# A change to a kernel

A Trainium2 kernel in Tile. Each change is traced through the code before it is run; then its result is given, and at the end why.

## The inputs

From the reference program:

~~~python
D_MODEL = 1024
BATCH = 1
SEQ = 1024
DEPTH = 2
HEAD_DIM = 64
RWKV_DIM = D_MODEL // 2
RWKV_HEADS = RWKV_DIM // HEAD_DIM
ATT_Q_HEADS = (D_MODEL - RWKV_DIM) // HEAD_DIM
ATT_KV_HEADS = 2
ATT_GROUP = ATT_Q_HEADS // ATT_KV_HEADS
ATT_DIM = ATT_Q_HEADS * HEAD_DIM
KV_DIM = ATT_KV_HEADS * HEAD_DIM
LORA_W = 64
LORA_A = 64
LORA_G = 128
SHIFT_DIM = 3 * RWKV_DIM + LORA_W + LORA_A + LORA_G
IN_DIM = SHIFT_DIM + ATT_DIM + 2 * KV_DIM
WINDOW = 128
BLOCK = 128
CONV_WIDTH = 31
D_FF = 4 * D_MODEL
RMS_EPS = 1e-6
LN_EPS = 1e-5
GN_EPS = 64e-5
N_EVEN = (DEPTH + 1) // 2
N_ODD = DEPTH // 2
kernel_name = 'hybrid_rwkv7_swa_sink_conformer_conv'
_first_inputs = setup_inputs
_narrow_inputs = setup_inputs
~~~

The reference program's inputs, by name, type and shape:

~~~text
x: float32 [1, 1024, 1024]
norm_mix_g: float32 [2, 1024]
norm_ffn_g: float32 [2, 1024]
final_norm_g: float32 [1024]
hy_w_in: float32 [1, 1024, 2560]
hy_mu: float32 [1, 1792]
hy_w0: float32 [1, 512]
hy_w_up: float32 [1, 64, 512]
hy_a0: float32 [1, 512]
hy_a_up: float32 [1, 64, 512]
hy_g_up: float32 [1, 128, 512]
hy_k_k: float32 [1, 8, 64]
hy_k_a: float32 [1, 8, 64]
hy_r_k: float32 [1, 8, 64]
hy_gn_g: float32 [1, 8, 64]
hy_gn_b: float32 [1, 8, 64]
hy_sinks: float32 [1, 8]
hy_w_out: float32 [1, 1024, 1024]
cv_pw1_w: float32 [1, 1024, 2048]
cv_pw1_b: float32 [1, 2048]
cv_dw_w: float32 [1, 31, 1024]
cv_dw_b: float32 [1, 1024]
cv_ln_g: float32 [1, 1024]
cv_ln_b: float32 [1, 1024]
cv_pw2_w: float32 [1, 1024, 1024]
cv_pw2_b: float32 [1, 1024]
mlp_w1: float32 [2, 1024, 4096]
mlp_w2: float32 [2, 4096, 1024]
~~~

## The kernel

This version passes the check below. Parts that the changes do not touch are left out, as marked.

~~~python
import math
from contextlib import ExitStack
import concourse.bass as bass
import concourse.tile as tile
from concourse import mybir
from concourse.masks import make_identity
from concourse._compat import with_exitstack
F32 = mybir.dt.float32
F32R = mybir.dt.float32r
I32 = mybir.dt.int32
AF = mybir.ActivationFunctionType
ALU = mybir.AluOpType
AX = mybir.AxisListType
PSUM = bass.MemoryType.PSUM
DRAM = bass.MemoryType.DRAM
P = 128
D = 1024
S = 1024
H = 512
NK = D // P
# ... lines 21 to 26 stand in the diff
        self.nlo = 0
        self.open = []
    def pool(self, name, bufs=1, space=None, side=None):
        kw = {}
        if space is not None:
            kw["space"] = space
        if side is not None:
            kw["side"] = side
        cm = self.tc.tile_pool(name=name, bufs=bufs, **kw)
        pool = cm.__enter__()
        self.open.append(cm)
        return cm, pool
    def close(self, cm=None):
        if cm is None:
            cm = self.open[-1]
        self.open.remove(cm)
        cm.__exit__(None, None, None)
# ... lines 44 to 50 stand in the diff
        nc.vector.memset(ones, 1.0)
        blk = self.blk = cp.tile([P, P], F32, name="blk")
        nc.vector.memset(blk, 0.0)
        nc.vector.memset(blk[0:64, 0:64], 1.0)
        nc.vector.memset(blk[64:128, 64:128], 1.0)
        eps = self.eps = cp.tile([P, 4], F32, name="eps")
        nc.vector.memset(eps[:, 0:1], 1e-6)
# ... lines 58 to 67 stand in the diff
            nc.gpsimd.affine_select(out=m2[sl, 0, :], in_=m2[sl, 0, :], pattern=[[1, 64]],
# ... lines 69 to 75 stand in the diff
            c0 = 32 * (b % 2)
            nc.gpsimd.memset(lv[sl, 0, c0 + 16:c0 + 32], 1.0)
            nc.gpsimd.affine_select(out=lv[sl, 0, c0 + 16:c0 + 32], in_=lv[sl, 0, c0 + 16:c0 + 32],
                                    pattern=[[0, 16]], compare_op=ALU.is_ge, fill=0.0, base=15,
# ... lines 80 to 86 stand in the diff
            c0 = 2 * (b % 2)
            nc.gpsimd.memset(bd[sl, c0:c0 + 2], 1.0)
            nc.gpsimd.affine_select(out=bd[sl, c0:c0 + 1], in_=bd[sl, c0:c0 + 1], pattern=[[0, 1]],
# ... lines 90 to 100 stand in the diff
                                fill=1e30, base=128, channel_multiplier=1)
        nc.gpsimd.affine_select(out=rel, in_=rel, pattern=[[1, 256]], compare_op=ALU.is_gt,
                                fill=1e30, base=0, channel_multiplier=-1)
        rows = []
        self.col = {}
        def add(name, ap, n):
            rows.append((name, ap, n))
        for i in range(2):
            add(f"nm{i}", A["norm_mix_g"][i].rearrange("(n p) -> n p", p=P), 8)
            add(f"nf{i}", A["norm_ffn_g"][i].rearrange("(n p) -> n p", p=P), 8)
        add("mu", A["hy_mu"][0].rearrange("(n p) -> n p", p=P), 14)
        add("w0", A["hy_w0"][0].rearrange("(n p) -> n p", p=P), 4)
        add("a0", A["hy_a0"][0].rearrange("(n p) -> n p", p=P), 4)
# ... lines 114 to 130 left out
        par = self.par = cp.tile([P, sum(g[1] for g in groups)], F32, name="par")
        off = 0
        cm, tp = self.pool("ptmp", bufs=2, side="right")
        cm2, pp = self.pool("ppsum", bufs=2, space=PSUM)
        for g, n in groups:
# ... lines 136 to 138 left out
            while i < len(g):
                name, ap, m = g[i]
                self.col[name] = off + o
                if name.startswith("dw"):
# ... lines 143 to 148 left out
                    nc.scalar.dma_start(out=t[o:o + 8 * cnt, :],
                                        in_=A["cv_dw_w"][0, j0:j0 + cnt].rearrange("j (n p) -> (j n) p", p=P))
# ... lines 151 to 157 left out
            nc.tensor.transpose(out=ps[:, 0:n], in_=t[0:n, :], identity=ident[0:n, 0:n])
            nc.vector.tensor_copy(out=par[:, off:off + n], in_=ps[:, 0:n])
            off += n
        self.close(cm2)
        self.close(cm)
        omu = self.omu = cp.tile([P, 14], F32, name="omu")
# ... lines 164 to 183 stand in the diff
    def lo(self, out, x, hi, dve=None):
        self.nlo += 1
        eng = self.nc.gpsimd if (self.nlo % 3 == 0 if dve is None else not dve) else self.nc.vector
# ... lines 187 to 197 stand in the diff
        mm = self.nc.tensor.matmul
        mm(ps, lhsT=whi, rhs=xhi, start=start, stop=False)
        mm(ps, lhsT=whi, rhs=xlo, start=False, stop=False)
        mm(ps, lhsT=wlo, rhs=xhi, start=False, stop=stop)
    def mmps(self):
# ... lines 203 to 280 stand in the diff
        return his, los
    def w_in_tile(self, hf, j, hs):
        his, los = hs
        w = self.A["hy_w_in"][0].rearrange("(k p) n -> p k n", p=P)
        whi, wlo = self.weight(w[:, :, j * P:(j + 1) * P], NK, P)
        ps = self.mmps()
# ... lines 287 to 293 stand in the diff
        if hf == 0:
            nc.vector.memset(t[:, 0:1], 0.0)
# ... lines 296 to 302 stand in the diff
        nc = self.nc
        mm = nc.tensor.matmul
        tt = nc.vector.tensor_tensor
        gtt = nc.gpsimd.tensor_tensor
        stt = nc.vector.scalar_tensor_tensor
        act = nc.scalar.activation
        scps = lambda: self.scps(ptag)
        V3 = lambda t: t.rearrange("p (c t) -> p c t", t=64)
        def T(tag, shape=(P, H), dt=F32):
            return sset.tile(list(shape), dt, name=tag, tag=tag)
        cs = slice(p * P, (p + 1) * P)
        ps_w = scps()
# ... lines 315 to 320 stand in the diff
        act(out=tD, in_=k, func=AF.Square, scale=self.pv("kk", p))
        ps_s = scps()
        mm(ps_s, lhsT=self.blk, rhs=tD, start=True, stop=True)
# ... lines 324 to 326 left out
        stt(out=tD, in0=k, scalar=self.pv("kk", p), in1=tD, op0=ALU.mult, op1=ALU.mult)
        nc.vector.tensor_tensor_scan(out=tA, data0=self.rst, data1=tA, initial=0.0, op0=ALU.mult, op1=ALU.add)
        act(out=tB, in_=tA, func=AF.Exp, scale=-CDEC)
        act(out=tA, in_=tA, func=AF.Exp, scale=CDEC)
        pl = T("pl", (P, 8))
        nc.vector.tensor_copy(out=pl, in_=V3(tB)[:, :, 63])
        ar = T("ar", (P, 8, 2, 64))
        stt(out=ar[:, :, 0, 1:64], in0=V3(tD)[:, :, 1:64], scalar=-1.0, in1=V3(tB)[:, :, 0:63], op0=ALU.mult, op1=ALU.mult)
        nc.vector.tensor_scalar(out=ar[:, :, 0, 0:1], in0=V3(tD)[:, :, 0:1], scalar1=-1.0, scalar2=None, op0=ALU.mult)
        tt(out=ar[:, :, 1, :], in0=V3(r), in1=V3(tB), op=ALU.mult)
        act(out=tE, in_=tC, func=AF.Identity, scale=self.pv("ka", p), bias=self.oka[:, p:p + 1])
        tt(out=tE, in0=tE, in1=k, op=ALU.mult)
        gtt(out=tC, in0=tC, in1=tD, op=ALU.mult)
        stt(out=r, in0=r, scalar=self.pv("rk", p), in1=tE, op0=ALU.mult, op1=ALU.mult)
        ps_b = scps()
        mm(ps_b, lhsT=self.blk, rhs=r, start=True, stop=True)
        tt(out=r, in0=ps_b, in1=v, op=ALU.mult)
        bon = r
        tt(out=tF, in0=tC, in1=tA, op=ALU.mult)
        gtt(out=tG, in0=tE, in1=tA, op=ALU.mult)
        plb = pl.rearrange("p (c o) -> p c o", o=1).to_broadcast([P, 8, 64])
        gtt(out=V3(tC), in0=V3(tF), in1=plb, op=ALU.mult)
        gtt(out=V3(tE), in0=V3(tG), in1=plb, op=ALU.mult)
# ... lines 350 to 361 left out
        for src, low, qq in ((tG, ak, aq), (tF, ab, bq)):
            for hp in range(2):
                hs = slice(64 * hp, 64 * hp + 64)
                ps = scps()
                for u in range(4):
                    for q in range(2):
                        c = 2 * u + q
                        mm(ps[64 * q:64 * q + 64, u * P:(u + 1) * P], lhsT=src[hs, c * 64:(c + 1) * 64],
                           rhs=ar[hs, c, :, :], start=(u == 0), stop=(u == 3), skip_group_check=True)
                psv = ps.rearrange("p (u x t) -> p u x t", x=2, t=64)
                for x, dst in ((0, low), (1, qq)):
                    tt(out=dst[:, :, hp, :], in0=psv[:, :, x, :],
                       in1=self.m2[:, x:x + 1, :].to_broadcast([P, 4, 64]), op=ALU.mult)
        gps = scps()
        gv = U4(gps)
        for u in range(4):
            for h in range(2):
                for q in range(2):
                    qs = slice(64 * q, 64 * q + 64)
                    mm(gv[qs, u, h, :], lhsT=ak[qs, u, h, :], rhs=vt[qs, u, h, :], start=(u == 0 and h == 0),
                       stop=(u == 3 and h == 1), skip_group_check=True)
        gz = tG
# ... lines 384 to 397 stand in the diff
        j3 = xj.rearrange("g (i c) -> g i c", c=16)
        for j in range(15):
            n, m = 15 - j, j + 1
            tt(out=j3[:, 0:n, 0:m], in0=a3[:, j, j + 1:16].unsqueeze(2).to_broadcast([64, n, m]),
               in1=x3[:, j:j + 1, 0:m].to_broadcast([64, n, m]), op=ALU.mult)
            tt(out=x3[:, j + 1:16, 0:m], in0=x3[:, j + 1:16, 0:m], in1=j3[:, 0:n, 0:m], op=ALU.add)
        nc.vector.tensor_copy(out=xt.rearrange("g (c i) -> g c i", i=16), in_=xi.rearrange("g (i c) -> g c i", c=16))
        ws = []
        for nm, src in (("x", xi), ("t", xt)):
# ... lines 407 to 424 left out
        def prod(lt, rt):
            ps = scps()
            pv = ps.rearrange("p (g t) -> p g t", t=64)
# ... lines 428 to 434 left out
        nc.scalar.copy(out=Z, in_=prod(A16, X))
        px, pt = prod(XT, Z), prod(Z, XT)
        tt(out=X, in0=px, in1=X, op=ALU.add)
        tt(out=XT, in0=pt, in1=XT, op=ALU.add)
        Z = tB
        nc.scalar.copy(out=Z, in_=prod(A32, X))
        tt(out=XT, in0=prod(Z, XT), in1=XT, op=ALU.add)
# ... lines 442 to 450 left out
        for c in range(8):
            u, q = c // 2, c % 2
            qs = slice(64 * q, 64 * q + 64)
            for hp in range(2):
                hs = slice(64 * hp, 64 * hp + 64)
# ... lines 456 to 464 left out
            for hp in range(2):
                hs = slice(64 * hp, 64 * hp + 64)
# ... lines 467 to 472 left out
        for hp in range(2):
            hs = slice(64 * hp, 64 * hp + 64)
# ... lines 475 to 480 left out
        ps = scps()
        pv = U4(ps)
        for u in range(4):
            for h in range(2):
                for q in range(2):
                    qs = slice(64 * q, 64 * q + 64)
                    first, last_ = (u == 0 and h == 0), (u == 3 and h == 1)
                    mm(pv[qs, u, h, :], lhsT=bq[qs, u, h, :], rhs=u4[qs, u, h, :], start=first, stop=False, skip_group_check=True)
                    mm(pv[qs, u, h, :], lhsT=aq[qs, u, h, :], rhs=vt[qs, u, h, :], start=False, stop=last_, skip_group_check=True)
        y, ysq = tB, tD
        tt(out=y, in0=ps, in1=tC, op=ALU.add)
        y3, yq3 = (t.rearrange("p (g t) -> p g t", t=64) for t in (y, ysq))
        m8 = T("m8", (P, 3, 8))
        nc.vector.tensor_reduce(out=m8[:, 0, :], in_=y3, axis=AX.X, op=ALU.add)
        nc.vector.tensor_scalar(out=m8[:, 0, :], in0=m8[:, 0, :], scalar1=1.0 / 64, scalar2=None, op0=ALU.mult)
        tt(out=y3, in0=y3, in1=m8[:, 0, :].unsqueeze(2).to_broadcast([P, 8, 64]), op=ALU.subtract)
        act(out=ysq, in_=y, func=AF.Square)
        nc.vector.tensor_reduce(out=m8[:, 1, :], in_=yq3, axis=AX.X, op=ALU.add)
# ... lines 499 to 512 stand in the diff
        kv = i // 2
        for u in range(4):
            b = 4 * hf + u
            lo = 128 if b == 0 else 0
            n = 256 - lo
            sc = self.tap.tile([P, 2, 256], F32, name="asc", tag="asc")
            ms = self.tap.tile([P, 5, 2], F32, name="ams", tag="ams")
            for h in range(2):
                hs = slice(64 * h, 64 * h + 64)
                ps = self.scps("at")
                nc.tensor.matmul(ps[:, 0:n], lhsT=qf[hs, u * P:(u + 1) * P],
                                 rhs=self.kd[kv][hs, u * P + lo:u * P + 256], start=True, stop=True)
# ... lines 525 to 530 left out
            for h in range(2):
                act(out=sc[:, h, lo:256], in_=sc[:, h, lo:256], func=AF.Exp, scale=0.125, bias=ms[:, 1, h:h + 1],
                    accum_out=ms[:, 2, h:h + 1])
# ... lines 534 to 540 left out
            ps = self.scps("at")
            kbs = range(1, 2) if b == 0 else range(2)
            for h in range(2):
                for kb in kbs:
                    o = (2 * h + kb) * P
                    nc.tensor.transpose(out=ps[:, o:o + P], in_=sc[:, h, kb * P:(kb + 1) * P], identity=self.ident)
            pt = self.tap.tile([P, 2, 256], F32, name="apt", tag="apt")
            nc.scalar.copy(out=pt[:, :, lo:256], in_=ps.rearrange("p (h k) -> p h k", h=2)[:, :, lo:256])
            out = self.scps("at")
            for h in range(2):
                hs = slice(64 * h, 64 * h + 64)
                for kb in kbs:
                    nc.tensor.matmul(out[hs, 0:P], lhsT=self.vd[:, u + kb, kv * 64:kv * 64 + 64],
                                     rhs=pt[:, h, kb * P:(kb + 1) * P], start=(kb == kbs[0]), stop=(kb == 1),
                                     skip_group_check=True)
            nc.vector.tensor_copy(out=mi[:, u * P:(u + 1) * P], in_=out[:, 0:P])
# ... lines 557 to 572 stand in the diff
            for i in range(2):
                nc.gpsimd.tensor_copy(out=kd[i][:, 0:128], in_=self.kcar[:, i, :])
        self.kd = kd
        for i in range(2):
            own, oth = slice(64 * i, 64 * i + 64), slice(64 * (1 - i), 64 * (1 - i) + 64)
            nc.scalar.copy(out=kd[i][own, 128:640], in_=ps[own, :])
            nc.sync.dma_start(out=kd[i][oth, 128:640], in_=kd[i][own, 128:640])
# ... lines 580 to 586 stand in the diff
            nc.gpsimd.tensor_copy(out=vd[:, 0, :], in_=self.vcar)
        self.vd = vd
        pst = self.scps("at")
        for u in range(4):
            nc.tensor.transpose(out=pst[:, u * P:(u + 1) * P], in_=vf[:, u * P:(u + 1) * P], identity=self.ident)
# ... lines 592 to 614 stand in the diff
        w = self.A["hy_w_out"][0].rearrange("(k p) n -> p k n", p=P)
        for c in range(NK):
            whi, wlo = self.weight(w[:, :, c * P:(c + 1) * P], NK, P)
            ps = self.mmps()
            for k in range(NK):
# ... lines 620 to 647 stand in the diff
                    for hh, (xs, _) in zip(hid, halves):
                        ps = self.mmps()
                        for k in range(4):
                            self.mm3(ps, whi[:, k, o * P:(o + 1) * P], wlo[:, k, o * P:(o + 1) * P], hh[0][k], hh[1][k],
# ... lines 652 to 657 stand in the diff
        w = self.A["cv_pw1_w"][0].rearrange("(k p) n -> p k n", p=P)
        for c in range(NK):
            whi, wlo = self.weight(w[:, :, (NK + c) * P:(NK + c + 1) * P], NK, P)
# ... lines 661 to 667 stand in the diff
            for k in range(NK):
                self.mm3(ps, whi[:, k, :], wlo[:, k, :], his[k], los[k], k == 0, k == NK - 1)
            u = us[c]
            if hf == 0:
                nc.gpsimd.memset(u[:, 0:NTAP - 1], 0.0)
            nc.vector.scalar_tensor_tensor(out=u[:, NTAP - 1:], in0=ps, scalar=self.pv("b1", c), in1=t, op0=ALU.add, op1=ALU.mult)
    def conv(self, us, accs):
        nc = self.nc
        for c in range(NK):
            u, acc = us[c], accs[c]
            nc.vector.tensor_scalar(out=acc, in0=u[:, 0:H], scalar1=self.pv("dw0", c), scalar2=self.pv("db", c),
                                    op0=ALU.mult, op1=ALU.add)
# ... lines 680 to 701 stand in the diff
            ps = self.mmps()
            for k in range(NK):
                self.mm3(ps, whi[:, k, :], wlo[:, k, :], his[k], los[k], k == 0, k == NK - 1)
            nc.vector.scalar_tensor_tensor(out=xs[c], in0=ps, scalar=self.pv("b2", c), in1=xs[c], op0=ALU.add, op1=ALU.add)
    def final(self, hf, xs):
        nc = self.nc
        gb = self.gfin
        for u in range(4):
            halves = []
            ss = self.tp.tile([P, 6], F32, name="fss", tag="fss", bufs=2)
            for h in range(2):
# ... lines 713 to 725 stand in the diff
            r0 = hf * H + u * P
# ... lines 727 to 785 stand in the diff
_INS = ['x', 'norm_mix_g', 'norm_ffn_g', 'final_norm_g', 'hy_w_in', 'hy_mu', 'hy_w0', 'hy_w_up', 'hy_a0', 'hy_a_up',
        'hy_g_up', 'hy_k_k', 'hy_k_a', 'hy_r_k', 'hy_gn_g', 'hy_gn_b', 'hy_sinks', 'hy_w_out', 'cv_pw1_w', 'cv_pw1_b',
        'cv_dw_w', 'cv_dw_b', 'cv_ln_g', 'cv_ln_b', 'cv_pw2_w', 'cv_pw2_b', 'mlp_w1', 'mlp_w2']
_OUTS = [((1, 1024, 1024), 'float32')]
def kernel(**inputs):
# ... lines 791 to 801 left out
    shape, dtype = _OUTS[0]
# ... lines 803 to 808 left out
~~~

## The check

Each version is built for the chip and then run in the instruction-level simulator with its race detector on. The run must end, and the outputs must be finite and agree with the reference within bounds. A version can fail by a data race, a semaphore race, a deadlock, NaN or inf, wrong values, a read of memory that it has not written, or a refusal by the build. The simulator fills memory that was never written with NaN and refuses most reads of bytes that still belong to an earlier tile. Tile gives a tile its slot at its first write; tiles of one tag take their slots in the order in which the code first writes them, while other ready work may be reordered; a deadlock over slots is found when the kernel is built. The race detector takes semaphore waits and drains, with what follows from them, as order. Queue order serves between TensorE's matmuls and transposes, except in the row-tile case below; on another engine it does not order a compute instruction's write after an earlier compute instruction's read, whatever the distance. It also counts as data races, when nothing orders them, two engines on one PSUM bank and 32-partition quadrant, reads included; two matmuls from different row tiles of one tiling mode into one bank and quadrant; and two Pool instructions in which different Q7 cores both read or both write the same 16 partitions, the cores being counted from each operand's start partition. A wait on an engine's compute instruction covers its earlier compute instructions. Most reads of SBUF or PSUM bytes last written under another tensor's name are refused, padding included.

## Change 1, to the kernel above

~~~diff
--- before.py
+++ after.py
@@ -21,6 +21,13 @@
 DFF = 4096
 CDEC = math.exp(-0.5)
 NTAP = 31
+class Ring:
+    def __init__(self, slots):
+        self.slots, self.i = slots, 0
+    def tile(self, shape, dt, name):
+        pool, tag = self.slots[self.i % len(self.slots)]
+        self.i += 1
+        return pool.tile(shape, dt, name=name, tag=tag, bufs=1)
 class Net:
     def __init__(self, ctx, tc, A, out):
         self.ctx, self.tc, self.nc, self.A, self.out = ctx, tc, tc.nc, A, out
@@ -44,7 +51,8 @@
     def constants(self):
         nc, A = self.nc, self.A
         _, cp = self.pool("const", side="left")
-        self.cp = cp
+        _, self.mip = self.pool("mi", bufs=8, side="right")
+        self.cma, ca = self.pool("consta", side="right")
         ident = self.ident = cp.tile([P, P], F32, name="ident")
         make_identity(nc, ident)
         ones = self.ones = cp.tile([P, P], F32, name="ones")
@@ -58,10 +66,10 @@
         nc.vector.memset(eps[:, 1:2], 1e-5)
         nc.vector.memset(eps[:, 2:3], 64e-5)
         nc.vector.memset(eps[:, 3:4], 0.0)
-        rst = self.rst = cp.tile([P, H], F32, name="rst")
+        rst = self.rst = ca.tile([P, H], F32, name="rst")
         nc.vector.memset(rst, 1.0)
         nc.vector.memset(rst.rearrange("p (c t) -> p c t", t=64)[:, :, 0:1], 0.0)
-        m2 = self.m2 = cp.tile([P, 2, 64], F32, name="m2")
+        m2 = self.m2 = ca.tile([P, 2, 64], F32, name="m2")
         nc.gpsimd.memset(m2, 1.0)
         for q in range(2):
             sl = slice(64 * q, 64 * q + 64)
@@ -69,7 +77,7 @@
                                     compare_op=ALU.is_gt, fill=0.0, base=0, channel_multiplier=-1)
             nc.gpsimd.affine_select(out=m2[sl, 1, :], in_=m2[sl, 1, :], pattern=[[1, 64]],
                                     compare_op=ALU.is_ge, fill=0.0, base=0, channel_multiplier=-1)
-        lv = self.lv = cp.tile([P, 2, 64], F32, name="lv")
+        lv = self.lv = ca.tile([P, 2, 64], F32, name="lv")
         nc.gpsimd.memset(lv, 0.0)
         for b in range(4):
             sl = slice(32 * b, 32 * b + 32)
@@ -80,7 +88,7 @@
                                     channel_multiplier=-1)
             if b % 2 == 0:
                 nc.gpsimd.memset(lv[sl, 1, 32:64], 1.0)
-        bd = self.bd = cp.tile([P, 4], F32, name="bd")
+        bd = self.bd = ca.tile([P, 4], F32, name="bd")
         nc.gpsimd.memset(bd, 0.0)
         for b in range(4):
             sl = slice(32 * b, 32 * b + 32)
@@ -90,11 +98,11 @@
                                     compare_op=ALU.is_ge, fill=0.0, base=15, channel_multiplier=-1)
             nc.gpsimd.affine_select(out=bd[sl, c0 + 1:c0 + 2], in_=bd[sl, c0 + 1:c0 + 2], pattern=[[0, 1]],
                                     compare_op=ALU.is_ge, fill=0.0, base=-16, channel_multiplier=1)
-        e16 = self.e16 = cp.tile([64, 256], F32, name="e16")
+        e16 = self.e16 = ca.tile([64, 256], F32, name="e16")
         nc.gpsimd.memset(e16, 1.0)
         nc.gpsimd.affine_select(out=e16, in_=e16, pattern=[[1, 16], [-1, 16]], compare_op=ALU.is_equal,
                                 fill=0.0, base=0, channel_multiplier=0)
-        rel = self.rel = cp.tile([P, 256], F32, name="rel")
+        rel = self.rel = ca.tile([P, 256], F32, name="rel")
         nc.gpsimd.iota(rel, pattern=[[-1, 256]], base=128, channel_multiplier=1,
                        allow_small_or_imprecise_dtypes=True)
         nc.gpsimd.affine_select(out=rel, in_=rel, pattern=[[-1, 256]], compare_op=ALU.is_ge,
@@ -164,20 +172,20 @@
         nc.vector.tensor_scalar(out=omu, in0=self.pv("mu", 0, 14), scalar1=-1.0, scalar2=1.0, op0=ALU.mult, op1=ALU.add)
         oka = self.oka = cp.tile([P, 4], F32, name="oka")
         nc.vector.tensor_scalar(out=oka, in0=self.pv("ka", 0, 4), scalar1=-1.0, scalar2=1.0, op0=ALU.mult, op1=ALU.add)
-        self.wa = cp.tile([P, 512], F32, name="wa")
+        self.wa = ca.tile([P, 512], F32, name="wa")
         nc.scalar.dma_start(out=self.wa[0:64, :], in_=A["hy_w_up"][0])
         nc.scalar.dma_start(out=self.wa[64:128, :], in_=A["hy_a_up"][0])
-        self.gup = cp.tile([P, 512], F32, name="gup")
+        self.gup = ca.tile([P, 512], F32, name="gup")
         nc.scalar.dma_start(out=self.gup, in_=A["hy_g_up"][0])
-        snk = cp.tile([P, 8], F32, name="snk")
+        snk = ca.tile([P, 8], F32, name="snk")
         nc.scalar.dma_start(out=snk, in_=A["hy_sinks"][0:1, :].to_broadcast([P, 8]))
-        self.snk8 = cp.tile([P, 8], F32, name="snk8")
+        self.snk8 = ca.tile([P, 8], F32, name="snk8")
         nc.vector.tensor_scalar(out=self.snk8, in0=snk, scalar1=8.0, scalar2=None, op0=ALU.mult)
         self.snk = snk
-        self.scar = cp.tile([P, 4, 64], F32, name="scar")
-        self.kcar = cp.tile([P, 2, P], F32, name="kcar")
-        self.vcar = cp.tile([P, P], F32, name="vcar")
-        self.carry = cp.tile([P, 14], F32, name="carry")
+        self.scar = ca.tile([P, 4, 64], F32, name="scar")
+        self.kcar = ca.tile([P, 2, P], F32, name="kcar")
+        self.vcar = ca.tile([P, P], F32, name="vcar")
+        self.carry = ca.tile([P, 14], F32, name="carry")
     def pv(self, name, i, n=1):
         c = self.col[name] + i
         return self.par[:, c:c + n]
@@ -187,11 +195,11 @@
         eng.tensor_tensor(out=out, in0=x, in1=hi.bitcast(F32), op=ALU.subtract)
     def weight(self, ap, a, b):
         nc = self.nc
-        raw = self.wp.tile([P, a, b], F32, name="wraw", tag="wraw", bufs=2)
+        raw = self.wraw.tile([P, a, b], F32, "wraw")
         nc.sync.dma_start(out=raw, in_=ap)
-        hi = self.wp.tile([P, a, b], F32R, name="whi", tag="whi", bufs=2)
+        hi = self.whi.tile([P, a, b], F32R, "whi")
         nc.scalar.copy(out=hi, in_=raw)
-        lo = self.wp.tile([P, a, b], F32R, name="wlo", tag="wlo", bufs=2)
+        lo = self.wlo.tile([P, a, b], F32R, "wlo")
         self.lo(lo, raw, hi)
         return hi, lo
     def mm3(self, ps, whi, wlo, xhi, xlo, start, stop):
@@ -203,78 +211,87 @@
         return self.mp.tile([P, H], F32, name="mm", tag="mm")
     def scps(self, tag):
         return self.sp.tile([P, H], F32, name=tag, tag=tag)
-    def hpair(self):
-        hh = self.hp.tile([P, NK, H], F32R, name="hh", tag="hh")
-        hl = self.hp.tile([P, NK, H], F32R, name="hl", tag="hl")
+    def hpair(self, w):
+        pool = self.hp[w]
+        hh = pool.tile([P, NK, H], F32R, name="hh", tag="hh")
+        hl = pool.tile([P, NK, H], F32R, name="hl", tag="hl")
         self.hcur = hh, hl
         return [hh[:, c, :] for c in range(NK)], [hl[:, c, :] for c in range(NK)]
-    def load_x(self, hf, u, pool, bufs=2):
+    def load_x(self, hf, u, pool, bufs=2, eng=None):
         t = pool.tile([P, D], F32, name="xrow", tag="xrow", bufs=bufs)
         r0 = hf * H + u * P
-        self.nc.sync.dma_start(out=t, in_=self.A["x"][0, r0:r0 + P, :])
+        (eng or self.nc.scalar).dma_start(out=t, in_=self.A["x"][0, r0:r0 + P, :])
         return t
-    def norm_first(self, hf):
-        nc = self.nc
-        his, los = self.hpair()
+    def norm_first(self, hf, xr, nb):
+        nc = self.nc
+        his, los = self.hpair(0)
         hh, hl = self.hcur
         for u in range(4):
-            t = self.load_x(hf, u, self.xr)
-            ss = self.xr.tile([P, 4], F32, name="xss", tag="xss", bufs=2)
+            t = self.load_x(hf, u, xr, nb, nc.sync if hf == 0 else nc.scalar)
+            ss = xr.tile([P, 4], F32, name="xss", tag="xss", bufs=2)
             for g in range(2):
-                ps = self.scps("at")
-                nc.scalar.activation(out=ps, in_=t[:, g * H:(g + 1) * H], func=AF.Square, accum_out=ss[:, g:g + 1])
+                y = xr.tile([P, H], F32, name="xq", tag="xy", bufs=nb)
+                nc.scalar.activation(out=y, in_=t[:, g * H:(g + 1) * H], func=AF.Square, accum_out=ss[:, g:g + 1])
             nc.vector.tensor_tensor(out=ss[:, 2:3], in0=ss[:, 0:1], in1=ss[:, 1:2], op=ALU.add)
             nc.scalar.activation(out=ss[:, 2:3], in_=ss[:, 2:3], func=AF.Sqrt, bias=self.eps[:, 0:1], scale=1.0 / D)
             nc.vector.reciprocal(out=ss[:, 3:4], in_=ss[:, 2:3])
-            nc.vector.scalar_tensor_tensor(out=t, in0=t, scalar=ss[:, 3:4], in1=self.gfirst, op0=ALU.mult, op1=ALU.mult)
+            nc.vector.tensor_scalar(out=t, in0=t, scalar1=ss[:, 3:4], scalar2=None, op0=ALU.mult)
             for g in range(2):
-                ps = self.scps("at")
+                ps = self.mmps()
                 for c in range(4):
                     nc.tensor.transpose(out=ps[:, c * P:(c + 1) * P], in_=t[:, (4 * g + c) * P:(4 * g + c + 1) * P],
                                         identity=self.ident)
-                pv = ps.rearrange("p (c t) -> p c t", c=4)
+                y = xr.tile([P, 4, P], F32, name="xy", tag="xy", bufs=nb)
+                nc.vector.tensor_tensor(out=y, in0=ps.rearrange("p (c t) -> p c t", c=4),
+                                        in1=self.pv("nm0", 4 * g, 4).unsqueeze(2).to_broadcast([P, 4, P]), op=ALU.mult)
                 o = slice(4 * g, 4 * g + 4), slice(u * P, (u + 1) * P)
-                nc.scalar.copy(out=hh[:, o[0], o[1]], in_=pv)
-                nc.vector.tensor_tensor(out=hl[:, o[0], o[1]], in0=pv, in1=hh[:, o[0], o[1]].bitcast(F32), op=ALU.subtract)
+                nc.scalar.copy(out=hh[:, o[0], o[1]], in_=y)
+                nc.vector.tensor_tensor(out=hl[:, o[0], o[1]], in0=y, in1=hh[:, o[0], o[1]].bitcast(F32), op=ALU.subtract)
         return his, los
-    def colsum(self, xs, sq, pool):
+    def colsum(self, xs, sq, pool, k="n"):
         nc = self.nc
         accs = []
         for par in range(2):
-            eng = nc.vector if par == 0 else nc.gpsimd
+            eng = nc.vector
             acc = prev = None
             for x in xs[4 * par:4 * par + 4]:
                 if sq:
-                    t = pool.tile([P, H], F32, name="sqt", tag="nt")
+                    if k == "l":
+                        t = self.tp2.tile([P, H], F32, name="lt", tag="lt")
+                    else:
+                        t = self.ntp.tile([P, H], F32, name="sqt", tag=self.nt)
                     nc.scalar.activation(out=t, in_=x, func=AF.Square)
                 else:
                     t = x
                 if prev is None:
                     prev = t
                 elif acc is None:
-                    acc = pool.tile([P, H], F32, name="acc", tag=f"acc{par}", bufs=1)
+                    acc = pool.tile([P, H], F32, name="acc", tag=f"nacc{par}", bufs=1)
                     eng.tensor_tensor(out=acc, in0=prev, in1=t, op=ALU.add)
                 else:
                     eng.tensor_tensor(out=acc, in0=acc, in1=t, op=ALU.add)
             accs.append(acc)
         tot = accs[0]
         nc.vector.tensor_tensor(out=tot, in0=accs[0], in1=accs[1], op=ALU.add)
-        ps = self.mmps()
+        ps = self.scps("sc1") if self.lnp is None else self.lnp.tile([P, H], F32, name="ln" + k, tag="ln" + k)
         nc.tensor.matmul(ps, lhsT=self.ones, rhs=tot, start=True, stop=True)
         return ps
-    def rstd(self, ps, eps, pool):
-        nc = self.nc
-        r = pool.tile([P, H], F32, name="rstd", tag="rstd", bufs=1)
+    def rstd(self, ps, eps, pool, k="n"):
+        nc = self.nc
+        r = pool.tile([P, H], F32, name="rstd", tag="nrstd", bufs=1)
         nc.scalar.activation(out=r, in_=ps, func=AF.Sqrt, bias=eps, scale=1.0 / D)
         nc.vector.reciprocal(out=r, in_=r)
         return r
-    def norm(self, xs, gname):
+    def norm(self, xs, gname, w):
+        with self.tc.high_priority():
+            return self.norm_(xs, gname, w)
+    def norm_(self, xs, gname, w):
         nc = self.nc
         pool = self.tp
         r = self.rstd(self.colsum(xs, True, pool), self.eps[:, 0:1], pool)
-        his, los = self.hpair()
+        his, los = self.hpair(w)
         for c in range(NK):
-            t = pool.tile([P, H], F32, name="nt", tag="nt")
+            t = self.ntp.tile([P, H], F32, name="nt", tag=self.nt)
             nc.vector.scalar_tensor_tensor(out=t, in0=xs[c], scalar=self.pv(gname, c), in1=r, op0=ALU.mult, op1=ALU.mult)
             nc.scalar.copy(out=his[c], in_=t)
             self.lo(los[c], t, his[c])
@@ -287,7 +304,7 @@
         for k in range(NK):
             self.mm3(ps, whi[:, k, :], wlo[:, k, :], his[k], los[k], k == 0, k == NK - 1)
         return ps
-    def shifted(self, hf, j, ps):
+    def shifted(self, hf, j, ps, tag):
         nc = self.nc
         t = self.ap.tile([P, H + 1], F32, name="sh", tag="sh", bufs=1)
         nc.scalar.activation(out=t[:, 1:H + 1], in_=ps, func=AF.Copy, scale=self.pv("mu", j))
@@ -296,7 +313,10 @@
             nc.vector.tensor_copy(out=self.carry[:, j:j + 1], in_=t[:, H:H + 1])
         else:
             nc.vector.tensor_copy(out=t[:, 0:1], in_=self.carry[:, j:j + 1])
-        o = self.ap.tile([P, H], F32, name="pm", tag="pm")
+        if tag in ("kx", "ky"):
+            o = self.kx.tile([P, H], F32, name=tag, tag=tag)
+        else:
+            o = self.ap.tile([P, H], F32, name=tag, tag=tag, bufs={"lg": 2, "krv": 8}[tag])
         nc.vector.scalar_tensor_tensor(out=o, in0=ps, scalar=self.omu[:, j:j + 1], in1=t[:, 0:H], op0=ALU.mult, op1=ALU.add)
         return o
     def scan(self, hf, p, r, k, v, la, gl, sset, ptag, mi):
@@ -315,6 +335,9 @@
         mm(ps_w, lhsT=self.wa[0:64, cs], rhs=la[0:64, :], start=True, stop=True)
         ps_a = scps()
         mm(ps_a, lhsT=self.wa[64:128, cs], rhs=la[64:128, :], start=True, stop=True)
+        psg = scps()
+        mm(psg, lhsT=self.gup[:, cs], rhs=gl, start=True, stop=True)
+        nc.scalar.copy(out=mi, in_=psg)
         tA, tB, tC, tD, tE, tF, tG = (T(x) for x in "ABCDEFG")
         act(out=tA, in_=ps_w, func=AF.Sigmoid, bias=self.pv("w0", p))
         act(out=tC, in_=ps_a, func=AF.Sigmoid, bias=self.pv("a0", p))
@@ -384,14 +407,13 @@
         nc.scalar.copy(out=gz, in_=gps)
         d1 = self.dp.tile([8, 16, 8, 64], F32, name="d1", tag="d1" + ptag)
         nc.sync.dma_start(out=d1.rearrange("b s g t -> (b s) g t"), in_=ab.rearrange("p u h t -> p (u h) t"))
-        at = T("at", (64, 256))
+        at, xi, xt, xj = tC[0:64, 0:256], tC[0:64, 256:512], tE[0:64, 0:256], tE[0:64, 256:512]
         d1f = d1.rearrange("(q b) s g t -> q b s g t", q=2)
         for q in range(2):
             for b in range(4):
                 i0 = (q * 4 + b) * 8
                 nc.sync.dma_start(out=at[i0:i0 + 8, :].rearrange("g (s t) -> g s t", t=16),
                                   in_=d1f[q, b, :, :, 16 * b:16 * b + 16].rearrange("s g t -> g s t"))
-        xi, xt, xj = T("xi", (64, 256)), T("xt", (64, 256)), T("xj", (64, 256))
         nc.gpsimd.tensor_copy(out=xi, in_=self.e16)
         x3 = xi.rearrange("g (i c) -> g i c", c=16)
         a3 = at.rearrange("g (s t) -> g s t", t=16)
@@ -499,14 +521,12 @@
         act(out=m8[:, 1, :], in_=m8[:, 1, :], func=AF.Sqrt, scale=1.0 / 64, bias=self.eps[:, 2:3])
         nc.vector.reciprocal(out=m8[:, 2, :], in_=m8[:, 1, :])
         tt(out=y3, in0=y3, in1=m8[:, 2, :].unsqueeze(2).to_broadcast([P, 8, 64]), op=ALU.mult)
-        psg = scps()
-        mm(psg, lhsT=self.gup[:, cs], rhs=gl, start=True, stop=True)
         ps = scps()
         for u in range(4):
             nc.tensor.transpose(out=ps[:, u * P:(u + 1) * P], in_=y[:, u * P:(u + 1) * P], identity=self.ident)
         act(out=ysq, in_=ps, func=AF.Identity, scale=self.pv("gg", p), bias=self.pv("gb", p))
         gtt(out=ysq, in0=ysq, in1=bon, op=ALU.add)
-        tt(out=mi, in0=psg, in1=ysq, op=ALU.mult)
+        gtt(out=mi, in0=mi, in1=ysq, op=ALU.mult)
     def attention(self, hf, i, qf, mi):
         nc = self.nc
         tt, stt, act = nc.vector.tensor_tensor, nc.vector.scalar_tensor_tensor, nc.scalar.activation
@@ -557,16 +577,47 @@
     def mixer_in(self, hf, hs, mi):
         nc = self.nc
         act = nc.scalar.activation
-        la = self.shifted(hf, 12, self.w_in_tile(hf, 12, hs))
-        gl = self.shifted(hf, 13, self.w_in_tile(hf, 13, hs))
-        act(out=la[0:64, :], in_=la[0:64, :], func=AF.Tanh)
-        act(out=gl, in_=gl, func=AF.Sigmoid)
-        for p in range(4):
-            k = self.shifted(hf, 4 + p, self.w_in_tile(hf, 4 + p, hs))
-            r = self.shifted(hf, p, self.w_in_tile(hf, p, hs))
-            v = self.shifted(hf, 8 + p, self.w_in_tile(hf, 8 + p, hs))
+        def rkv(p, tags):
+            j = (4 + p, 8 + p, p)
+            return [self.shifted(hf, j[i], self.w_in_tile(hf, j[i], hs), tags[i]) for i in range(3)]
+        def lora():
+            la = self.shifted(hf, 12, self.w_in_tile(hf, 12, hs), "lg")
+            gl = self.shifted(hf, 13, self.w_in_tile(hf, 13, hs), "lg")
+            act(out=la[0:64, :], in_=la[0:64, :], func=AF.Tanh)
+            act(out=gl, in_=gl, func=AF.Sigmoid)
+            return la, gl
+        def scan(p, kvr, lg):
             z = p % len(self.sset)
-            self.scan(hf, p, r, k, v, la, gl, self.sset[z], f"sc{z}", mi[p])
+            k, v, r = kvr
+            self.scan(hf, p, r, k, v, lg[0], lg[1], self.sset[z], f"sc{z}", mi[p])
+        if hf == 0:
+            lg = lora()
+            t = rkv(0, ["krv"] * 3)
+            scan(0, t, lg)
+            t = rkv(1, ["krv"] * 3)
+            scan(1, t, lg)
+            t2 = rkv(2, ["kx"] * 3)
+            t3 = rkv(3, ["kx"] * 3)
+            q = self.att_in(hf, hs)
+            for i in range(4):
+                self.attention(hf, i, q[i], mi[4 + i])
+            scan(2, t2, lg)
+            scan(3, t3, lg)
+        else:
+            t0 = rkv(0, ["krv"] * 3)
+            t1 = rkv(1, ["krv"] * 3)
+            lg = lora()
+            scan(0, t0, lg)
+            t2 = rkv(2, ["krv", "krv", "ky"])
+            t3 = rkv(3, ["ky", "krv", "ky"])
+            scan(1, t1, lg)
+            q = self.att_in(hf, hs)
+            scan(2, t2, lg)
+            scan(3, t3, lg)
+            for i in range(4):
+                self.attention(hf, i, q[i], mi[4 + i])
+    def att_in(self, hf, hs):
+        nc = self.nc
         ps = self.w_in_tile(hf, 18, hs)
         kd = [self.ap.tile([P, 640], F32, name=f"kd{i}", tag=f"kd{i}", bufs=1) for i in range(2)]
         if hf == 1:
@@ -580,7 +631,7 @@
             if hf == 0:
                 nc.gpsimd.tensor_copy(out=self.kcar[:, i, :], in_=kd[i][:, 512:640])
         ps = self.w_in_tile(hf, 19, hs)
-        vf = self.ap.tile([P, H], F32, name="pm", tag="pm")
+        vf = self.ap.tile([P, H], F32, name="vf", tag="krv", bufs=8)
         nc.scalar.copy(out=vf, in_=ps)
         vd = self.ap.tile([P, 5, P], F32, name="vd", tag="vd", bufs=1)
         if hf == 1:
@@ -592,23 +643,29 @@
         nc.scalar.copy(out=vd[:, 1:5, :].rearrange("p u k -> p (u k)"), in_=pst)
         if hf == 0:
             nc.gpsimd.tensor_copy(out=self.vcar, in_=vd[:, 4, :])
+        q = []
         for i in range(4):
             ps = self.w_in_tile(hf, 14 + i, hs)
-            qf = self.ap.tile([P, H], F32, name="pm", tag="pm")
+            tag, n = ("pq", 3) if i < 3 else ("krv", 8)
+            qf = self.ap.tile([P, H], F32, name="q" + tag, tag=tag, bufs=n)
             nc.scalar.copy(out=qf, in_=ps)
-            self.attention(hf, i, qf, mi[4 + i])
-    def w_out(self, hf, mi, xt):
+            q.append(qf)
+        return q
+    def x_in(self, hf, xt, ps_of):
         nc = self.nc
         for u in range(4):
-            row = self.load_x(hf, u, self.tp, 1)
             for g in range(2):
-                ps = self.mmps()
+                row = self.tp.tile([P, H], F32, name="xrow", tag="rel")
+                r0 = hf * H + u * P
+                nc.scalar.dma_start(out=row, in_=self.A["x"][0, r0:r0 + P, g * H:(g + 1) * H])
+                ps = ps_of()
                 for c in range(4):
-                    nc.tensor.transpose(out=ps[:, c * P:(c + 1) * P], in_=row[:, (4 * g + c) * P:(4 * g + c + 1) * P],
-                                        identity=self.ident)
+                    nc.tensor.transpose(out=ps[:, c * P:(c + 1) * P], in_=row[:, c * P:(c + 1) * P], identity=self.ident)
                 nc.scalar.copy(out=xt[:, 4 * g:4 * g + 4, u * P:(u + 1) * P], in_=ps.rearrange("p (c t) -> p c t", c=4))
-        xs = [xt[:, c, :] for c in range(NK)]
-        his, los = self.hpair()
+        return [xt[:, c, :] for c in range(NK)]
+    def w_out(self, hf, mi, xs, w_):
+        nc = self.nc
+        his, los = self.hpair(w_)
         for c in range(NK):
             nc.scalar.copy(out=his[c], in_=mi[c])
             self.lo(los[c], mi[c], his[c])
@@ -620,28 +677,31 @@
                 self.mm3(ps, whi[:, k, :], wlo[:, k, :], his[k], los[k], k == 0, k == NK - 1)
             nc.vector.tensor_tensor(out=xs[c], in0=ps, in1=xs[c], op=ALU.add)
         return xs
-    def mlp(self, layer, halves, blocks):
+    def mlp(self, layer, halves, blocks, ahead):
         nc = self.nc
         w1 = self.A["mlp_w1"][layer].rearrange("(k p) n -> p k n", p=P)
         w2 = self.A["mlp_w2"][layer].rearrange("(k p) n -> p k n", p=P)
-        for fb in blocks:
-            hid = [([], []) for _ in halves]
-            for ft in range(4):
+        hids = {}
+        def first(fb, fts):
+            hid = hids.setdefault(fb, [([], []) for _ in halves])
+            for ft in fts:
                 f = fb * 4 + ft
                 whi, wlo = self.weight(w1[:, :, f * P:(f + 1) * P], NK, P)
                 for hh, (xs, (his, los)) in zip(hid, halves):
                     ps = self.mmps()
                     for k in range(NK):
                         self.mm3(ps, whi[:, k, :], wlo[:, k, :], his[k], los[k], k == 0, k == NK - 1)
-                    t = self.tp.tile([P, H], F32, name="rel", tag="nt")
+                    t = self.tp.tile([P, H], F32, name="rel", tag="rel")
                     nc.scalar.activation(out=t, in_=ps, func=AF.Relu)
                     nc.scalar.activation(out=t, in_=t, func=AF.Square)
-                    hi = self.hid.tile([P, H], F32R, name="hidh", tag="hid")
-                    lo = self.hid.tile([P, H], F32R, name="hidl", tag="hid")
+                    hi = self.hid.tile([P, H], F32R, "hidh")
+                    lo = self.hid.tile([P, H], F32R, "hidl")
                     nc.vector.tensor_copy(out=hi, in_=t)
                     self.lo(lo, t, hi)
                     hh[0].append(hi)
                     hh[1].append(lo)
+        def second(fb):
+            hid = hids.pop(fb)
             for oc in range(4):
                 whi, wlo = self.weight(w2[:, fb * 4:fb * 4 + 4, oc * 256:(oc + 1) * 256], 4, 256)
                 for o in range(2):
@@ -652,6 +712,14 @@
                                      k == 0, k == 3)
                         x = xs[oc * 2 + o]
                         nc.vector.tensor_tensor(out=x, in0=ps, in1=x, op=ALU.add)
+        blocks = list(blocks)
+        first(blocks[0], range(4))
+        for i, fb in enumerate(blocks):
+            if i + 1 < len(blocks):
+                first(blocks[i + 1], range(ahead))
+            second(fb)
+            if i + 1 < len(blocks):
+                first(blocks[i + 1], range(ahead, 4))
     def conv_in(self, hf, hs, us):
         nc = self.nc
         his, los = hs
@@ -661,7 +729,7 @@
             ps = self.mmps()
             for k in range(NK):
                 self.mm3(ps, whi[:, k, :], wlo[:, k, :], his[k], los[k], k == 0, k == NK - 1)
-            t = self.tp.tile([P, H], F32, name="sig", tag="nt")
+            t = self.tp.tile([P, H], F32, name="sig", tag="rel")
             nc.scalar.activation(out=t, in_=ps, func=AF.Sigmoid, bias=self.pv("b1", NK + c))
             whi, wlo = self.weight(w[:, :, c * P:(c + 1) * P], NK, P)
             ps = self.mmps()
@@ -680,22 +748,29 @@
             for j in range(1, NTAP):
                 nc.vector.scalar_tensor_tensor(out=acc, in0=u[:, j:j + H], scalar=self.pv(f"dw{j}", c), in1=acc,
                                                op0=ALU.mult, op1=ALU.add)
-    def conv_out(self, accs, xs):
-        nc = self.nc
-        tp = self.tp
-        ps = self.colsum(accs, False, tp)
-        mean = tp.tile([P, H], F32, name="mean", tag="nt")
+    def conv_norm(self, accs, w):
+        with self.tc.high_priority():
+            return self.conv_norm_(accs, w)
+    def conv_norm_(self, accs, w):
+        nc = self.nc
+        tp = self.tp2
+        ps = self.colsum(accs, False, self.tp, "l")
+        mean = tp.tile([P, H], F32, name="mean", tag="lt")
         nc.scalar.activation(out=mean, in_=ps, func=AF.Copy, scale=1.0 / D)
         for c in range(NK):
-            nc.gpsimd.tensor_tensor(out=accs[c], in0=accs[c], in1=mean, op=ALU.subtract)
-        r = self.rstd(self.colsum(accs, True, tp), self.eps[:, 1:2], tp)
-        his, los = self.hpair()
+            nc.vector.tensor_tensor(out=accs[c], in0=accs[c], in1=mean, op=ALU.subtract)
+        r = self.rstd(self.colsum(accs, True, self.tp, "l"), self.eps[:, 1:2], self.tp, "l")
+        his, los = self.hpair(w)
         for c in range(NK):
             a = accs[c]
             nc.vector.scalar_tensor_tensor(out=a, in0=a, scalar=self.pv("lg", c), in1=r, op0=ALU.mult, op1=ALU.mult)
             nc.scalar.activation(out=a, in_=a, func=AF.Silu, bias=self.pv("lb", c))
             nc.scalar.copy(out=his[c], in_=a)
             self.lo(los[c], a, his[c])
+        return his, los
+    def conv_out(self, hs, xs):
+        nc = self.nc
+        his, los = hs
         w = self.A["cv_pw2_w"][0].rearrange("(k p) n -> p k n", p=P)
         for c in range(NK):
             whi, wlo = self.weight(w[:, :, c * P:(c + 1) * P], NK, P)
@@ -713,13 +788,13 @@
                 ps = self.mmps()
                 for c in range(4):
                     nc.tensor.transpose(out=ps[:, c * P:(c + 1) * P], in_=xs[4 * h + c][:, u * P:(u + 1) * P], identity=self.ident)
-                junk = self.tp.tile([P, H], F32, name="fj", tag="nt")
+                junk = self.tp.tile([P, H], F32, name="fj", tag="rel")
                 nc.scalar.activation(out=junk, in_=ps, func=AF.Square, accum_out=ss[:, h:h + 1])
                 halves.append(ps)
             nc.vector.tensor_tensor(out=ss[:, 2:3], in0=ss[:, 0:1], in1=ss[:, 1:2], op=ALU.add)
             nc.scalar.activation(out=ss[:, 3:4], in_=ss[:, 2:3], func=AF.Sqrt, bias=self.eps[:, 0:1], scale=1.0 / D)
             nc.vector.reciprocal(out=ss[:, 4:5], in_=ss[:, 3:4])
-            o = self.tp.tile([P, D], F32, name="fo", tag="xrow", bufs=1)
+            o = self.fp.tile([P, D], F32, name="fo", tag="fo", bufs=2)
             for h in range(2):
                 nc.vector.scalar_tensor_tensor(out=o[:, h * H:(h + 1) * H], in0=halves[h], scalar=ss[:, 4:5],
                                                in1=gb[:, h * H:(h + 1) * H], op0=ALU.mult, op1=ALU.mult)
@@ -727,59 +802,88 @@
             nc.sync.dma_start(out=self.out[0, r0:r0 + P, :], in_=o)
     def run(self):
         nc = self.nc
+        self.lnp = None
         self.constants()
-        _, self.mp = self.pool("mm", bufs=2, space=PSUM)
+        cmmp, self.mp = self.pool("mm", bufs=2, space=PSUM)
         cmsp, self.sp = self.pool("sc", bufs=2, space=PSUM)
         _, self.dp = self.pool("dram", bufs=2, space=DRAM)
-        _, self.wp = self.pool("w", side="left")
-        _, self.hp = self.pool("h", bufs=1, side="left")
-        _, self.mip = self.pool("mi", bufs=12, side="right")
-        cmap, self.ap = self.pool("ap", bufs=8, side="right")
+        _, wp = self.pool("w", side="left")
+        wslots = {n: [(wp, n + str(i)) for i in range(2)] for n in ("wraw", "whi", "wlo")}
+        self.wraw, self.whi, self.wlo = (Ring(wslots[n]) for n in ("wraw", "whi", "wlo"))
+        _, hp0 = self.pool("h", bufs=1, side="left")
+        self.hp = [hp0]
+        cmap, self.ap = self.pool("ap", side="right")
         cmtap, self.tap = self.pool("tap", bufs=1, side="right")
         cms0, s0 = self.pool("s0", side="right")
-        cmxr, self.xr = self.pool("xr", side="left")
-        self.gfirst = self.xr.tile([P, D], F32, name="gfirst")
-        nc.scalar.dma_start(out=self.gfirst, in_=self.A["norm_mix_g"][0:1, :].to_broadcast([P, D]))
+        cmxr, xr = self.pool("xr", side="left")
+        cms1, xr0 = self.pool("xr0", side="left")
+        h0 = self.norm_first(0, xr0, 3)
+        self.close(cms1)
+        cmkx, self.kx = self.pool("kx", bufs=6, side="left")
         cms1, s1 = self.pool("s1", side="left")
-        h0 = self.norm_first(0)
         self.sset = [s0, s1]
         mi0 = [self.mip.tile([P, H], F32, name="mi", tag="mi") for _ in range(8)]
         self.mixer_in(0, h0, mi0)
-        h1 = self.norm_first(1)
+        h1 = self.norm_first(1, xr, 1)
         self.close(cms1)
+        self.close(cmkx)
         self.close(cmxr)
         self.sset = [s0]
         _, self.xp = self.pool("x0", side="left")
         x0 = self.xp.tile([P, NK, H], F32, name="x0")
-        _, self.tp = self.pool("tmp", bufs=3, side="left")
-        _, self.hid = self.pool("hid", bufs=8, side="left")
+        cmt, self.tp = self.pool("tmp", bufs=3, side="left")
+        self.nt, self.ntp = "rel", self.tp
+        _, hidp = self.pool("hid", side="left")
+        hslots = [(hidp, f"hid{i}") for i in range(8)]
+        self.hid = Ring(hslots)
+        cmky, self.kx = self.pool("ky", bufs=3, side="left")
         mi1 = [self.mip.tile([P, H], F32, name="mi", tag="mi") for _ in range(8)]
         self.mixer_in(1, h1, mi1)
-        x0 = self.w_out(0, mi0, x0)
-        self.mlp(0, [(x0, self.norm(x0, "nf0"))], range(8))
-        for cm in (cms0, cmtap, cmap):
+        x0 = self.x_in(0, x0, lambda: self.scps("sc1"))
+        x0 = self.w_out(0, mi0, x0, 0)
+        self.mlp(0, [(x0, self.norm(x0, "nf0", 0))], range(8), 0)
+        self.close(cmky)
+        for cm in (cms0, cmtap, cmap, self.cma):
             self.close(cm)
+        self.close(cmsp)
+        _, self.lnp = self.pool("lnp", bufs=1, space=PSUM)
+        _, self.mp = self.pool("mmb", bufs=4, space=PSUM)
         _, xp1 = self.pool("x1", side="right")
         x1 = xp1.tile([P, NK, H], F32, name="x1")
-        _, up = self.pool("u", side="right")
-        gp = self.gfin = up.tile([P, D], F32, name="gfin")
-        nc.sync.dma_start(out=gp, in_=self.A["final_norm_g"].rearrange("(o d) -> o d", o=1).to_broadcast([P, D]))
-        x1 = self.w_out(1, mi1, x1)
-        us = [[up.tile([P, NTAP - 1 + H], F32, name="u", tag=f"u{c}", bufs=1) for c in range(NK)]]
-        self.conv_in(0, self.norm(x0, "nm1"), us[0])
+        _, hp1 = self.pool("h1", bufs=1, side="right")
+        self.hp.append(hp1)
+        _, wp2 = self.pool("w2", side="right")
+        hslots += [(wp2, f"hid{8 + i}") for i in range(4)]
+        _, self.tp2 = self.pool("tmp2", bufs=2, side="right")
+        self.nt, self.ntp = "nt", self.tp2
+        cmu, up = self.pool("u", side="right")
+        x1 = self.x_in(1, x1, lambda: self.lnp.tile([P, H], F32, name="lnn", tag="lnn"))
+        x1 = self.w_out(1, mi1, x1, 1)
+        us = [up.tile([P, NTAP - 1 + H], F32, name="u", tag=f"u{c}", bufs=1) for c in range(NK)]
+        self.conv_in(0, self.norm(x0, "nm1", 0), us)
+        self.mlp(0, [(x1, self.norm(x1, "nf0", 1))], range(8), 2)
         acc0 = [self.mip.tile([P, H], F32, name="acc", tag="mi") for _ in range(8)]
-        self.conv(us[0], acc0)
-        self.mlp(0, [(x1, self.norm(x1, "nf0"))], range(8))
-        self.conv_out(acc0, x0)
+        self.conv(us, acc0)
+        c0 = self.conv_norm(acc0, 0)
+        n1 = self.norm(x1, "nm1", 1)
+        self.conv_out(c0, x0)
         for c in range(NK):
-            nc.gpsimd.tensor_copy(out=us[0][c][:, 0:NTAP - 1], in_=us[0][c][:, H:H + NTAP - 1])
-        self.conv_in(1, self.norm(x1, "nm1"), us[0])
+            nc.gpsimd.tensor_copy(out=us[c][:, 0:NTAP - 1], in_=us[c][:, H:H + NTAP - 1])
+        self.conv_in(1, n1, us)
+        n0 = self.norm(x0, "nf1", 0)
+        self.mlp(1, [(x0, n0)], range(7), 2)
         acc1 = [self.mip.tile([P, H], F32, name="acc", tag="mi") for _ in range(8)]
-        self.conv(us[0], acc1)
-        self.mlp(1, [(x0, self.norm(x0, "nf1"))], range(8))
-        self.conv_out(acc1, x1)
+        self.conv(us, acc1)
+        self.close(cmu)
+        c1 = self.conv_norm(acc1, 1)
+        self.conv_out(c1, x1)
+        n1 = self.norm(x1, "nf1", 1)
+        self.mlp(1, [(x0, n0)], [7], 0)
+        _, self.fp = self.pool("fin", bufs=1, side="right")
+        gp = self.gfin = self.fp.tile([P, D], F32, name="gfin")
+        nc.scalar.dma_start(out=gp, in_=self.A["final_norm_g"].rearrange("(o d) -> o d", o=1).to_broadcast([P, D]))
         self.final(0, x0)
-        self.mlp(1, [(x1, self.norm(x1, "nf1"))], range(8))
+        self.mlp(1, [(x1, n1)], range(8), 2)
         self.final(1, x1)
         while self.open:
             self.close()
~~~

### Trace

1. The hunks, in order.
   - `Ring` cycles over (pool, tag) slots with `bufs=1`.
   - Constants are split: `ca` ("consta", right side) takes rst, m2, lv, bd, e16, rel, wa, gup, snk, snk8 and the carries. `mi` drops from 12 to 8 slots.
   - `weight` draws from Rings. `hpair(w)` picks a pool. `norm_first` uses tags `xrow`/`xy`, with the gain as a column of `par`.
   - `colsum`, `rstd` and `norm` get new tags, all Vector adds, and high priority.
   - `shifted` gets tags lg, krv, kx, ky. `scan` computes psg early into `mi`, and at/xi/xt/xj become slices of tC and tE.
   - `mixer_in` is reordered, with `att_in` split out of it and `x_in` split out of `w_out`.
   - `mlp` runs `ahead`. `conv_norm` is split from `conv_out`. `fo` moves to its own pool.
   - `run` has new pools, PSUM `lnp`/`mmb`, and a new order of phases.

2. Pool stacks. Right: mi, consta, ptmp (closed), ap, tap, s0, then closes s0, tap, ap, consta. Left: const, w, h, xr, xr0 (closed), kx, s1, then closes s1, kx, xr; next x0, tmp, hid, ky, closing ky. Later the right side holds x1, h1, w2, tmp2, u, closes u, and opens fin. Every close takes the top of its side.

3. PSUM. First phase: mm 2, and tags sc0, sc1, at with 2 each make 6, total 8 banks. After `self.close(cmsp)`: mm 2, lnn 1, lnl 1, mmb 4, total 8. It fits exactly.

4. SBUF in half 0, as a byte difference from the passing code.
   - mi: 4 x 2048 less, -8192.
   - ap: pm 16384 becomes krv 16384 + lg 4096 + pq 6144, +10240.
   - The four [64,256] tiles vanish from both scan sets, -8192.
   - xr: xrow 8192 + gfirst 4096 become 4096 + 2048, -6144.
   - kx: 6 x 2048, +12288.
   - The sum is 0. The constants only change side. xr0 (12288 + 6144 and small change) sits where kx and s1 come later, and is smaller.

5. SBUF in half 1: mi -8192, ap +10240, the scan set -4096, xrow gone from tmp -4096, ky 3 x 2048 = +6144. The sum is 0 again. hid stays at 8 x 2048.

6. SBUF last phase. Left: about 3 KiB const, w 24, h 32, x0 16, tmp 12, hid 16, about 103 KiB. Right: mi 16, x1 16, h1 32, w2 8, tmp2 8, u about 17, about 97 KiB. Near 200 KiB against the roughly 208 usable in the Trainium skill's SBUF page. fin takes 4 + 8 = 12 KiB where u was 17. No overflow.

7. norm_first. The Square output goes to `y` in SBUF, `ss[:, 0:1]` and `[1:2]` get the sums, and t is scaled by ss[:,3:4]. The transposed block c is multiplied by column 4g+c of nm0, which is norm_mix_g[0] in 128-wide pieces. That equals the old row gain. The only PSUM input of the multiply is ps; the gain is in SBUF. Legal and equal.

8. scan, early psg. `nc.scalar.copy(out=mi, in_=psg)` writes mi before `gtt(out=mi, in0=mi, in1=ysq)` reads it. The Pool operands are all SBUF, so the no-PSUM rule holds.

9. scan, slices. Is tC or tE needed after xi/at overwrite it? They hold b·pl and k·pl. The later readers of these contents stand in omitted lines 350-361. The printed lines show tC read at `in1=tC` near the end, where it must hold the state part of y, not b·pl; its writer is omitted. No printed line reads the old contents after the slices are written. The slices are read at partitions 0-63 only, each written before use: at by eight DMAs of 8 rows, xi by the e16 copy, xt by the copy from xi, xj per step before its add.

10. mi with 8 slots. mi1's first write waits for a mi0 tile, whose last read is in `w_out(0)`, later in code. Can w_out(0) run meanwhile? It needs hh/hl of hp0, released when every w_in tile of half 1 is done, and the w and mm tags in the same order.
    - The krv order is t0 three, t1 three, t2 two, then t3.v as 9th, vf as 10th, q3 as 11th. Three releases are needed.
    - t0.k and t0.v are read well before the end of scan 0. t0.r is `bon`, read by `gtt(out=ysq, in0=ysq, in1=bon)`, which comes before the mi product. ky holds t2.r, t3.k, t3.r: three of three. pq takes q0..q2.
    - The wait on mi alone therefore does not hold the third release.

11. Correction to step 10: psg keeps one of two sc0 slots while mi is blocked, so scan 0 of half 1 must get through on the other. ps_s, ps_b and the four score tiles are each evacuated before the next is needed. `px, pt`: X += px needs only px, and pt reads Z and XT, so px frees the slot first. gps is copied out at once. The final y tiles go one by one. The chunk loop (lines 442-480) is omitted; whether it holds two tiles at once cannot be seen. This is the main residual risk, a deadlock.

12. x_in(0) and the norm of x0 use `sc1`, which no scan of half 1 uses (`self.sset = [s0]`). att_in's pst precedes every attention use of "at" in half 1, so blocked attention outputs do not hold it. No printed cycle remains.

13. The later right-side pools need mixer_in(1) finished, which needs w_out(0) only. No cycle. acc0 needs mi1's release by w_out(1), earlier in code; acc1 needs acc0's in conv_norm.

14. mlp ahead. `hslots +=` extends the very list the hid Ring holds. After 64 tiles the index is 64 % 12 = 4. Block 0 takes slots 4-11, ahead takes 0-3, second(0) reads block 0, and the next four take 4-7, already read. The middle block repeats this. ahead=0 with 8 slots: second(fb) is emitted before the next block's first. Blocks 0-6 and then [7] cover all eight for x0.

15. hpair. hp0: norm nm1, c0, n0. n0 stays until block [7] and nothing takes hp0 between. hp1: w_out(1), nf0, n1, c1, nf1, each read before the next. colsum needs two of nt's 2 buffers; in code order, lt holds mean alone until all subtractions, then squares. No shortage.

16. Convolution. us is filled by conv_in(0), read by conv, columns H..H+29 are copied to 0..29, then conv_in(1) writes from 30. x0 and x1 get the same additions in an equivalent order.

17. Weighing. No printed line yields a race, a bad operand or a wrong value. Space is unchanged to the byte in both tight phases. The riskiest new access is the mi slot reuse with psg held; it closes on the printed part by the read of `bon` before the mi product, with the omitted chunk loop as the doubt. Second is the reuse of tC/tE. The forecast is a pass, with deadlock the most likely failure.

Verdict before the run: it passes the check (chance of passing: 77 in 100).

### Result

The version passed the check.

## Why change 1 passed

A near version was refused by the build:

~~~text
ValueError: Not enough space for pool "hid" with 16 kb per partition, max_allocated=0 in MemoryType.SB. There was 12.0625 kb per partition left
  Pool allocated at kernel.py:43
  line 907, in kernel: Net(ctx, tc, args, out).run()
  line 886, in run: self.close()
  line 50, in close: cm.__exit__(None, None, None)
~~~

From that version to this one (the hunks that bear on the fault; 5 others are left out):

~~~diff
--- before.py
+++ after.py
@@ -253,9 +253,12 @@
         accs = []
         for par in range(2):
-            eng = nc.vector if par == 0 else nc.gpsimd
+            eng = nc.vector
             acc = prev = None
             for x in xs[4 * par:4 * par + 4]:
                 if sq:
-                    t = pool.tile([P, H], F32, name="sqt", tag=self.nt if k == "n" else "lt")
+                    if k == "l":
+                        t = self.tp2.tile([P, H], F32, name="lt", tag="lt")
+                    else:
+                        t = self.ntp.tile([P, H], F32, name="sqt", tag=self.nt)
                     nc.scalar.activation(out=t, in_=x, func=AF.Square)
                 else:
@@ -289,5 +292,5 @@
         his, los = self.hpair(w)
         for c in range(NK):
-            t = pool.tile([P, H], F32, name="nt", tag=self.nt)
+            t = self.ntp.tile([P, H], F32, name="nt", tag=self.nt)
             nc.vector.scalar_tensor_tensor(out=t, in0=xs[c], scalar=self.pv(gname, c), in1=r, op0=ALU.mult, op1=ALU.mult)
             nc.scalar.copy(out=his[c], in_=t)
@@ -792,5 +795,5 @@
             nc.scalar.activation(out=ss[:, 3:4], in_=ss[:, 2:3], func=AF.Sqrt, bias=self.eps[:, 0:1], scale=1.0 / D)
             nc.vector.reciprocal(out=ss[:, 4:5], in_=ss[:, 3:4])
-            o = self.tp.tile([P, D], F32, name="fo", tag="fo", bufs=1)
+            o = self.fp.tile([P, D], F32, name="fo", tag="fo", bufs=2)
             for h in range(2):
                 nc.vector.scalar_tensor_tensor(out=o[:, h * H:(h + 1) * H], in0=halves[h], scalar=ss[:, 4:5],
@@ -830,5 +833,5 @@
         x0 = self.xp.tile([P, NK, H], F32, name="x0")
         cmt, self.tp = self.pool("tmp", bufs=3, side="left")
-        self.nt = "rel"
+        self.nt, self.ntp = "rel", self.tp
         _, hidp = self.pool("hid", side="left")
         hslots = [(hidp, f"hid{i}") for i in range(8)]
@@ -850,13 +853,9 @@
         _, hp1 = self.pool("h1", bufs=1, side="right")
         self.hp.append(hp1)
-        _, up = self.pool("u", side="right")
         _, wp2 = self.pool("w2", side="right")
-        for n in wslots:
-            wslots[n].append((wp2, n + "2"))
         hslots += [(wp2, f"hid{8 + i}") for i in range(4)]
-        self.nt = "nt"
         _, self.tp2 = self.pool("tmp2", bufs=2, side="right")
-        gp = self.gfin = up.tile([P, D], F32, name="gfin")
-        nc.sync.dma_start(out=gp, in_=self.A["final_norm_g"].rearrange("(o d) -> o d", o=1).to_broadcast([P, D]))
+        self.nt, self.ntp = "nt", self.tp2
+        cmu, up = self.pool("u", side="right")
         x1 = self.x_in(1, x1, lambda: self.lnp.tile([P, H], F32, name="lnn", tag="lnn"))
         x1 = self.w_out(1, mi1, x1, 1)
@@ -876,8 +875,12 @@
         acc1 = [self.mip.tile([P, H], F32, name="acc", tag="mi") for _ in range(8)]
         self.conv(us, acc1)
+        self.close(cmu)
         c1 = self.conv_norm(acc1, 1)
         self.conv_out(c1, x1)
         n1 = self.norm(x1, "nf1", 1)
         self.mlp(1, [(x0, n0)], [7], 0)
+        _, self.fp = self.pool("fin", bufs=1, side="right")
+        gp = self.gfin = self.fp.tile([P, D], F32, name="gfin")
+        nc.scalar.dma_start(out=gp, in_=self.A["final_norm_g"].rearrange("(o d) -> o d", o=1).to_broadcast([P, D]))
         self.final(0, x0)
         self.mlp(1, [(x1, n1)], range(8), 2)
~~~

The version could most easily break in space, in the half-1 phase, where `tmp`, `hid` and `ky` stack on the left under `mi`, `consta`, `ap`, `tap` and `s0` on the right. The rule: a pool takes all its tags' bytes while it is open, including tags first used much later.

The near version failed at `hid`: 16 kb wanted, 12.0625 kb left. Its `tmp` also held the late tag `nt` (`pool.tile(..., tag=self.nt)` with `pool = self.tp`, three buffers, 6 kb) and `fo` (4 kb). This version takes `nt` from `self.ntp`, which becomes `self.tp2` on the right after `ap` and `s0` close, and takes `fo` from `self.fp`, opened after `self.close(cmu)`. That returns at least 10 kb: 22.0625 kb against 16 for `hid` and 6 for `ky`, so likely 0.0625 kb or more remains (not printed by a run). The tag `lt` also moves from `pool` to `self.tp2`; whether that `pool` was `tmp` in the near version is not printed, and if it was, more was freed. The sum against the earlier passing kernel agrees: it comes to zero in both tight phases.

Slot order also holds. In half 1, `psg` may wait for a `mi` slot, yet `bon` is read before the product with `mi`, `x_in` uses `sc1`, and the 11 `krv` tiles need only three releases from eight slots. The run passing shows that the omitted chunk loop closes no cycle.

The trace in hindsight. The forecast was right. Step 5 decided the space: -8192, +10240, -4096, -4096 and +6144 do sum to 0, and step 4 likewise. It did not say that `fo` formerly shared the `xrow` tag, so moving `fo` out is part of that saving. Steps 10 to 12 closed the slot order; 11 `krv` tiles and three `ky` tiles recount correctly, and so do slots 4 to 11 and 0 to 3 in step 14. Steps 9 and 11 rested on left-out lines: the rewriting of `tC` and the chunk loop's PSUM use. The pass settles both doubts for the checker; the chip was not run.

To carry over. When pools are split or moved between the two sides of SBUF, charge each pool with every tag it will ever serve, including tags set later through a variable such as `self.nt`, and add up the phase in which most pools are open together.
